# A change to a kernel

A Trainium2 kernel in Tile. Each change is traced through the code before it is run; then its result is given, and at the end why.

## The inputs

From the reference program:

~~~python
D_MODEL = 1024
BATCH = 1
SEQ = 256
DEPTH = 1
D_RNN = 1024
RNN_BLOCKS = 16
RNN_BW = D_RNN // RNN_BLOCKS
CONV_W = 4
LRU_C = 8.0
N_HEADS = 16
N_KV = 4
HEAD_DIM = 64
GROUP = N_HEADS // N_KV
WINDOW = 128
BLOCK_Q = 128
Q_DIM = N_HEADS * HEAD_DIM
KV_DIM = N_KV * HEAD_DIM
N_EXPERTS = 32
TOP_K = 4
D_FF = 1024
SWIGLU_LIMIT = 7.0
SWIGLU_ALPHA = 1.702
MOE_BLOCK = 128
EPS = 1e-6
SPLITS = (D_RNN, D_RNN, Q_DIM, KV_DIM, KV_DIM, D_MODEL, D_MODEL)
D_IN = sum(SPLITS)
kernel_name = "hybrid_rglru_swa_sink_moe_block"
_drawn_inputs = setup_inputs
def setup_inputs(seed: int = 0) -> dict:
    key = jax.random.key(seed)
    ks = jax.random.split(key, 24)
    f32 = jnp.float32
    L = DEPTH
    def nrm(k, shape, scale):
        return jax.random.normal(k, shape, f32) * scale
    def gain(k, shape):
        return 1.0 + 0.05 * jax.random.normal(k, shape, f32)
    u = jax.random.uniform(ks[12], (L, D_RNN), f32, 0.9, 0.999)
    sig = u ** (1.0 / LRU_C)
    rg_lambda = jnp.log(sig) - jnp.log1p(-sig)
    return {
        "x": nrm(ks[0], (BATCH, SEQ, D_MODEL), 1.0),
        "c": nrm(ks[1], (BATCH, D_MODEL), 1.0),
        "w_ada": nrm(ks[2], (L, D_MODEL, 6 * D_MODEL), 0.5 * D_MODEL ** -0.5),
        "b_ada": nrm(ks[3], (L, 6 * D_MODEL), 0.02),
        "norm_pre_mix": gain(ks[4], (L, D_MODEL)),
        "norm_post_mix": gain(ks[5], (L, D_MODEL)),
        "norm_pre_ffn": gain(ks[6], (L, D_MODEL)),
        "norm_post_ffn": gain(ks[7], (L, D_MODEL)),
        "w_in": nrm(ks[8], (L, D_MODEL, D_IN), D_MODEL ** -0.5),
        "b_in": nrm(ks[9], (L, D_IN), 0.02),
        "conv_w": nrm(ks[10], (L, CONV_W, D_RNN), CONV_W ** -0.5),
        "conv_b": nrm(ks[11], (L, D_RNN), 0.02),
        "rg_w_a": nrm(ks[13], (L, RNN_BLOCKS, RNN_BW, RNN_BW), RNN_BW ** -0.5),
        "rg_b_a": nrm(ks[14], (L, D_RNN), 0.02),
        "rg_w_x": nrm(ks[15], (L, RNN_BLOCKS, RNN_BW, RNN_BW), RNN_BW ** -0.5),
        "rg_b_x": nrm(ks[16], (L, D_RNN), 0.02),
        "rg_lambda": rg_lambda,
        "attn_sinks": nrm(ks[17], (L, N_HEADS), 0.5),
        "w_o_rnn": nrm(ks[18], (L, D_RNN, D_MODEL), D_RNN ** -0.5),
        "w_o_attn": nrm(ks[19], (L, Q_DIM, D_MODEL), Q_DIM ** -0.5),
        "w_out": nrm(ks[20], (L, D_MODEL, D_MODEL), D_MODEL ** -0.5),
        "router_w": nrm(ks[21], (L, D_MODEL, N_EXPERTS), D_MODEL ** -0.5),
        "router_b": nrm(ks[22], (L, N_EXPERTS), 0.01),
        "moe_w1": nrm(jax.random.fold_in(ks[23], 0), (L, N_EXPERTS, D_MODEL, 2 * D_FF), D_MODEL ** -0.5),
        "moe_b1": nrm(jax.random.fold_in(ks[23], 1), (L, N_EXPERTS, 2 * D_FF), 0.02),
        "moe_w2": nrm(jax.random.fold_in(ks[23], 2), (L, N_EXPERTS, D_FF, D_MODEL), D_FF ** -0.5),
        "moe_b2": nrm(jax.random.fold_in(ks[23], 3), (L, N_EXPERTS, D_MODEL), 0.02),
    }
def setup_inputs(seed=0):
    import zlib
    import numpy as np
    out = dict(_drawn_inputs(seed))
    spreads = {}
    factors = {'norm_post_ffn': 4.123,
     'rg_b_a': 8.0,
     'rg_b_x': 8.0,
     'attn_sinks': 4.331,
     'router_b': 3.359,
     'moe_b1': 8.0,
     'moe_b2': 8.0}
    for name, (base, spread) in spreads.items():
        noise = np.random.default_rng([zlib.crc32(name.encode()), seed]).standard_normal(out[name].shape)
        drawn = base * np.exp(spread * noise) if base else spread * noise
        out[name] = __import__('jax').numpy.asarray(drawn.astype(out[name].dtype))
    for name, factor in factors.items():
        out[name] = (out[name] * factor).astype(out[name].dtype)
    return out
~~~

## The kernel

This version passes the check below. Parts that the changes do not touch are left out, as marked.

~~~python
import math
from contextlib import ExitStack
import concourse.bass as bass
import concourse.tile as tile
from concourse import mybir
from concourse._compat import with_exitstack
F32 = mybir.dt.float32
F32R = mybir.dt.float32r
I32 = mybir.dt.int32
AF = mybir.ActivationFunctionType
OP = mybir.AluOpType
AX = mybir.AxisListType
ENG = mybir.EngineType
P = 128
D = 1024
S = 256
KC = D // P
NH = 16
E = 32
CAP = 64
ROUNDS = ((0, CAP), (64, 32), (96, 64), (160, 64), (224, 32))
EPS = 1e-6
LIMIT = 7.0
ALPHA = 1.702
RING = 16
AGAIN = 6
NEG = -1.0e30
ADA_WITH = {2: 2, 3: 2, 4: 1, 5: 1, 8: 1, 9: 1, 10: 1, 12: 1, 13: 1, 14: 1, 15: 1, 18: 1, 19: 1, 20: 1}
BIG = 3.0e38
VEC = {}
# ... lines 31 to 36 left out
NVEC = _o
ROWS = {"v": (0, 256), "sink": (256, 16), "rb": (272, 32)}
NROW = 304
@with_exitstack
def tile_hybrid_block(ctx: ExitStack, tc: tile.TileContext, x_in, c, vecs, rows, w_ada, w_g1, w_qk, w_v, w_gate,
                      w_bd, w_or, w_oa, w_o, w_router, w1, b1, w2, b2, out):
    nc = tc.nc
    consts = ctx.enter_context(tc.tile_pool(name="consts", bufs=1))
    big = ctx.enter_context(tc.tile_pool(name="big", bufs=1))
    ring = ctx.enter_context(tc.tile_pool(name="ring", bufs=RING))
    sm = ctx.enter_context(tc.tile_pool(name="sm", bufs=2))
    psum = ctx.enter_context(tc.tile_pool(name="psum", bufs=1, space=bass.MemoryType.PSUM))
    before_experts = ExitStack()
    tmp = before_experts.enter_context(tc.tile_pool(name="tmp", bufs=8))
    ctx.enter_context(tc.manual_schedule())
    def wtile(src, shape, queue=nc.sync):
        t = ring.tile([P] + list(shape), F32, name="w", tag="w")
        queue.dma_start(out=t, in_=src)
        return t
    def rtile(shape, name):
        return ring.tile([P] + list(shape), F32, name=name, tag="w")
    def t2(shape=(512,), parts=P, name="t2"):
        return tmp.tile([parts] + list(shape), F32, name=name, tag="t2")
    def bank(tag, shape=(512,), parts=P):
        return psum.tile([parts] + list(shape), F32, name="bank_" + tag, tag=tag, bufs={"p": 3, "a": 5}[tag])
    x = big.tile([P, 2, D], F32, name="x", tag="x")
# ... lines 63 to 67 left out
    wada = [ring.tile([P, 2, D], F32, name="w", tag="w")]
    for n in range(2):
        nc.sync.dma_start(out=wada[0][:, n], in_=w_ada[0, :, n])
    vec = consts.tile([P, NVEC], F32, name="vec")
    nc.scalar.dma_start(out=vec, in_=vecs)
    def v(name, j=None):
        o, w = VEC[name]
        return vec[:, o:o + w] if j is None else vec[:, o + j:o + j + 1]
    small = consts.tile([P, 8], F32, name="small")
    eps, warm, ssq, nv, den_g = [small[:, i:j] for i, j in ((0, 1), (1, 2), (2, 4), (4, 6), (6, 8))]
# ... lines 78 to 84 left out
    lt = consts.tile([P, 4, 8], F32, name="lt")
# ... lines 86 to 90 left out
    ident = consts.tile([P, P], F32, name="ident")
    nc.vector.tensor_scalar(ident, diff, 0.0, None, op0=OP.is_equal)
    ada = consts.tile([P, 48], F32, name="ada")
    def ada_dot(wt, n, j):
        nc.vector.scalar_tensor_tensor(wt[:, n], wt[:, n], 1.0, sc_, op0=OP.mult, op1=OP.mult,
                                       accum_out=ada[:, j:j + 1])
    def rstd(ss, n):
        r = sm.tile([P, 2], F32, name="rs")
        nc.scalar.activation(r[:, :n], ss, AF.Sqrt, bias=eps, scale=1.0 / D)
        nc.vector.reciprocal(r[:, :n], r[:, :n])
        return r
# ... lines 102 to 112 left out
    scb = consts.tile([P, KC], F32, name="scb")
# ... lines 114 to 117 left out
    am = consts.tile([P, 2, KC], F32, name="am")
    xr = big.tile([P, KC, S + 3], F32, name="xr", tag="A")
    nc.vector.memset(xr[:, :, 0:3], 0.0)
    def split(w, pool=True):
        parts = []
        for h in range(2):
            t = ring.tile([P, 2, D], F32R, name="hl", tag="w")
            c_ = slice(h * D, (h + 1) * D)
            nc.scalar.activation(t[:, 0], w[:, c_], AF.Copy)
            (nc.gpsimd if h and pool else nc.vector).tensor_tensor(t[:, 1], w[:, c_], t[:, 0], op=OP.subtract)
            parts.append((t[:, 0], t[:, 1]))
        return parts
    def mm3(o, w, z, start, stop, **kw):
        nc.tensor.matmul(o, w[1], z[0], start=start, stop=False, **kw)
        nc.tensor.matmul(o, w[0], z[1], start=False, stop=False, **kw)
        nc.tensor.matmul(o, w[0], z[0], start=False, stop=stop, **kw)
    hTh = big.tile([P, KC, S], F32R, name="hTh", tag="h")
    hTl = ring.tile([P, KC, S], F32R, name="hTl", tag="w")
    def split_h(k):
        nc.scalar.activation(hTh[:, k], hT[k], AF.Copy)
        nc.vector.tensor_tensor(hTl[:, k], hT[k], hTh[:, k], op=OP.subtract)
# ... lines 139 to 153 left out
    PLAIN = 1
# ... lines 155 to 182 left out
    iota = consts.tile([P, S], F32, name="iota")
# ... lines 184 to 194 left out
    gr = big.tile([P, KC, S], F32, name="gr", tag="gr")
    qT = big.tile([P, KC, S], F32, name="qT", tag="q")
    kT = big.tile([P, 2, S], F32, name="kT", tag="k")
    vv = big.tile([P, 2, S], F32, name="vv", tag="v")
    nc.vector.tensor_scalar(v("b_q"), v("b_q"), 0.125, None, op0=OP.mult)
    def mm_pair(w, z, mid, late=False):
        b = bank("p", (2, S))
        turns = [(n, k) for n in range(2) for k in range(KC)]
        if late:
            turns.sort(key=lambda nk: nk[1])
        for i, (n, k) in enumerate(turns):
            if i == KC:
                mid()
            mm3(b[:, n], [t[:, k * P:(k + 1) * P] for t in w[n]], [t[:, k] for t in z], k == 0 and (n == 0 or not late),
                k == KC - 1, skip_group_check=True)
        return b
    def mm_v(w, z, mid):
        mid()
        b = bank("p", (2, S))
        for t in range(2):
            for k in range(KC):
                mm3(b[:, t], [u[:, k, t * P:(t + 1) * P] for u in z],
                    [u[:, k % 4 * S:(k % 4 + 1) * S] for u in w[k // 4]], k == 0, k == KC - 1)
        return b
    def ev_k(b):
        for n in range(2):
            nc.scalar.activation(kT[:, n], b[:, n], AF.Identity, bias=v("b_k", n))
    def ev_q(i, b):
        for n in range(2):
            f = 2 * i + n
            nc.scalar.activation(qT[:, f], b[:, n], AF.Identity, bias=v("b_q", f), scale=0.125)
    def ev_v(b):
        nc.vector.tensor_tensor(vv, b, row[:, None, 0:256].to_broadcast([P, 2, S]), op=OP.add)
    mgate = {}
    def ev_gate(i, b):
        if i % 4 == 0:
            mgate[i // 4] = big.tile([P, KC, S], F32, name="mgate", tag="A" if i >= 4 else "sgr")
        for n in range(2):
            f = 2 * (i % 4) + n
            nc.scalar.activation(mgate[i // 4][:, f], b[:, n], AF.Sigmoid if i >= 4 else AF.Identity,
                                 bias=v("b_ga_r" if i >= 4 else "b_ga_a", f))
    late = {}
    def ada_run(j):
        for n in range(2):
            ada_dot(late[j], n, 2 * j + n)
    xcs, U = {}, {}
    def unit(u):
        if u not in U:
            t = rtile((4, 2, S), "rnn")
            U[u] = [t[:, i] for i in range(4)]
        return U[u]
    def conv_start(u):
        xc = xcs[u] = t2((2, S), name="xc")
        for n in range(2):
            f = 2 * u + n
            nc.scalar.activation(xc[:, n], xr[:, f, 0:S], AF.Identity, scale=v("cw0", f), bias=v("cb", f))
    def conv(u):
        xc = xcs[u]
        for n in range(2):
            f = 2 * u + n
            for w in range(1, 4):
                nc.vector.scalar_tensor_tensor(xc[:, n], xr[:, f, w:w + S], v(f"cw{w}", f), xc[:, n],
                                               op0=OP.mult, op1=OP.add)
    def rnn_mm(u):
        xc = xcs[u]
        ba, bx = bank("a", (2, S)), bank("a", (2, S))
        for n in range(2):
            f = 2 * u + n
            for i, b in enumerate((ba, bx)):
                for h in range(2):
                    hs = slice(h * 64, (h + 1) * 64)
                    nc.tensor.matmul(b[hs, n], wbd[hs, i, f], xc[hs, n], start=True, stop=True)
        return ba, bx
    def rnn_gates(u, bb):
        _, r_, i_, a_ = unit(u)
        for n in range(2):
            f = 2 * u + n
            nc.scalar.activation(r_[:, n], bb[0][:, n], AF.Sigmoid, bias=v("rba", f))
            nc.scalar.activation(i_[:, n], bb[1][:, n], AF.Sigmoid, bias=v("rbx", f))
        nc.gpsimd.tensor_tensor(i_, xcs[u], i_, op=OP.mult)
    def gelu(u):
        g = gr[:, 2 * u:2 * u + 2]
        z = unit(u)[0]
        nc.vector.tensor_tensor(z, g, g, op=OP.mult)
        nc.vector.tensor_scalar(z, z, 0.044715, 1.0, op0=OP.mult, op1=OP.add)
        nc.gpsimd.tensor_tensor(z, z, g, op=OP.mult)
    def gelu2(u):
        g, z = gr[:, 2 * u:2 * u + 2], unit(u)[0]
        nc.scalar.activation(z, z, AF.Sigmoid, scale=2.0 * math.sqrt(2.0 / math.pi))
        nc.gpsimd.tensor_tensor(g, z, g, op=OP.mult)
    def decay(u):
        y, r_, i_, a_ = U[u]
        for n in range(2):
            f = 2 * u + n
            nc.scalar.activation(a_[:, n], r_[:, n], AF.Exp, scale=lt[:, 3, f:f + 1])
            nc.scalar.activation(r_[:, n], r_[:, n], AF.Tanh, scale=lt[:, 0, f:f + 1])
    def decay2(u):
        y, r_, i_, a_ = U[u]
        z = t2((2, S))
        nc.vector.tensor_tensor(z, a_, a_, op=OP.mult)
        nc.vector.scalar_tensor_tensor(r_, z, 1.0, r_, op0=OP.add, op1=OP.mult)
    def mult_sqrt(u):
        nc.scalar.activation(U[u][1], U[u][1], AF.Sqrt)
    yr, ya = [], []
    def scan(u):
        y, r_, i_, a_ = U[u]
        nc.vector.memset(r_[:, :, 0:1], 1.0)
        nc.vector.tensor_tensor(i_, i_, r_, op=OP.mult)
        for n in range(2):
            nc.vector.tensor_tensor_scan(y[:, n], a_[:, n], i_[:, n], 0.0, op0=OP.mult, op1=OP.add)
        c_ = slice(2 * u, 2 * u + 2)
        nc.vector.tensor_tensor(y, gr[:, c_], y, op=OP.mult)
    def y_parts(u):
        y, c_ = U[u][0], slice(2 * u, 2 * u + 2)
        if not yr:
            yr.extend(ring.tile([P, KC, S], F32R, name="yr", tag="w") for _ in range(2))
        nc.scalar.activation(yr[0][:, c_], y, AF.Copy)
        nc.vector.tensor_tensor(yr[1][:, c_], y, yr[0][:, c_], op=OP.subtract)
    slopes = [2.0 ** (-8.0 * (h + 1) / NH) for h in range(NH)]
    STEPS = ((0, (0, 1, 2, 3)), (1, (0, 1)), (1, (2, 3)))
    hold, mxs, nms, ess, dens = {}, {}, {}, {}, {}
    def att_mm(pr, st):
        blk, gs = STEPS[st]
        n = P * (blk + 1)
        bb = [bank("a", (len(gs), n)) for _ in range(2)]
        for i, g in enumerate(gs):
            for half in range(2):
                hs = slice(half * 64, (half + 1) * 64)
                nc.tensor.matmul(bb[half][:, i], qT[hs, pr * 4 + g, blk * P:(blk + 1) * P], kT[hs, pr, 0:n],
                                 start=True, stop=True)
        return bb
    def att_tile(pr, half, blk, g0):
        return hold[pr, half][:, blk + g0 // 2].rearrange("p (g n) -> p g n", n=P * (blk + 1))
    def att_max(pr, st, bb):
        if st == 0:
            for half in range(2):
                hold[pr, half] = rtile((3, 512), "att")
            mxs[pr] = sm.tile([P, 2, 8], F32, name="mx")
        blk, gs = STEPS[st]
        n = P * (blk + 1)
        nd = nd0 if blk == 0 else nd1
        for half in range(2):
            t = att_tile(pr, half, blk, gs[0])
            for i, g in enumerate(gs):
                nc.vector.scalar_tensor_tensor(t[:, i], nd[:, :n], slopes[pr * 8 + half * 4 + g], bb[half][:, i],
                                               op0=OP.mult, op1=OP.add)
            nc.vector.tensor_reduce(mxs[pr][:, blk, half * 4 + gs[0]:half * 4 + gs[0] + len(gs)], t, axis=AX.X,
                                    op=OP.max)
        if st == 2:
            skp = row[:, None, 256 + 8 * pr:264 + 8 * pr].to_broadcast([P, 2, 8])
            nms[pr], ess[pr], dens[pr] = [sm.tile([P, 2, 8], F32, name=n_) for n_ in ("nm", "es", "den")]
            nc.vector.tensor_tensor(mxs[pr], mxs[pr], skp, op=OP.max)
            nc.vector.tensor_scalar(nms[pr], mxs[pr], -1.0, None, op0=OP.mult)
            nc.vector.tensor_tensor(ess[pr], nms[pr], skp, op=OP.add)
    def att_exp(pr, half):
        if half == 0:
            nc.scalar.activation(ess[pr], ess[pr], AF.Exp)
        for blk, gs in STEPS:
            t = att_tile(pr, half, blk, gs[0])
            for i, g in enumerate(gs):
                h = half * 4 + g
                nc.scalar.activation(t[:, i], t[:, i], AF.Exp, bias=nms[pr][:, blk, h:h + 1],
                                     accum_out=dens[pr][:, blk, h:h + 1])
    def att_norm(pr, half):
        den = dens[pr][:, :, half * 4:half * 4 + 4]
        nc.vector.tensor_tensor(den, den, ess[pr][:, :, half * 4:half * 4 + 4], op=OP.add)
        nc.vector.reciprocal(den, den)
        for blk, gs in STEPS:
            t = att_tile(pr, half, blk, gs[0])
            nc.gpsimd.tensor_tensor(t, t, den[:, blk, gs[0]:gs[0] + len(gs), None].to_broadcast(list(t.shape)),
                                    op=OP.mult)
    pTs = {}
    def att_turn(pr, blk, kbs):
        for kb in kbs:
            for half in range(2):
                b = bank("a", (4, P))
                for g in range(4):
                    t = att_tile(pr, half, blk, 0 if blk == 0 else g // 2 * 2)
                    gi = g if blk == 0 else g % 2
                    nc.tensor.transpose(b[:, g], t[:, gi, kb * P:(kb + 1) * P], ident)
                pT = pTs[kb, half] = t2((4, P))
                if half == 0:
                    nc.scalar.activation(pT, b, AF.Copy)
                else:
                    nc.vector.tensor_copy(pT, b)
    def att_apply(pr, blk):
        o = bank("a", (4, P))
        for kb in range(blk + 1):
            for half in range(2):
                kv = pr * 2 + half
                nc.tensor.matmul(o[half * 64:(half + 1) * 64], vv[:, kb, kv * 64:(kv + 1) * 64], pTs[kb, half],
                                 start=kb == 0, stop=kb == blk)
        if not ya:
            ya.append(big.tile([P, KC, S], F32R, name="ya", tag="q"))
            ya.append(ring.tile([P, KC, S], F32R, name="ya", tag="w"))
# ... lines 390 to 392 left out
    W = [w_qk[i] for i in range(5)] + [w_v] + [w_gate[i] for i in range(8)]
    W += [w_oa[i] for i in range(4)] + [w_or[i] for i in range(4)] + [w_o[i] for i in range(4)]
    NW = len(W)
    w_in_, whl = {}, {}
    loads, rest = [], [*range(8, 12), *range(16, 20), *range(12, 16), *range(20, 24)]
    for i in range(NW):
        loads.append(("w", i))
        for _ in range(ADA_WITH.get(i - 1, 0)):
            loads.append(("a", rest.pop(0)))
    assert not rest
    def load_until(i):
        while loads and (i is None or ("w", i) in loads or loads[0][0] == "a"):
            kind, m = loads.pop(0)
            if kind == "a":
                late[m] = wtile(w_ada[m], (2, D))
            else:
                w_in_[m] = wtile(W[m], (2048,))
    late_work = []
    def AHEAD(i):
        return 2 if i < 12 else 3 if i < 15 else 4
    def step(i, ev, mid=lambda: None):
        if i + 1 < NW:
            whl[i + 1] = split(w_in_[i + 1], i < 24)
        for f in late_work:
            f()
        load_until(min(i + AHEAD(i), NW - 1))
        z = (hTh, hTl) if i < 14 else ya if i < 18 else yr
        if i >= 22:
            late_work.clear()
            return
        b = mm_v(whl.pop(i), z, mid) if i == 5 else mm_pair(whl.pop(i), z, mid, i in (14, 18))
        late_work[:] = [lambda: ev(b)]
    nxt_ada = [m for _, m in loads if _ == "a"]
    def adas(n=1):
        for _ in range(n):
            ada_run(nxt_ada.pop(0))
    load_until(1)
    row = consts.tile([P, NROW], F32, name="row")
    nc.sync.dma_start(out=cb, in_=w_bd)
    nc.sync.dma_start(out=row, in_=bass.AP(tensor=rows.tensor, offset=rows.offset, ap=[[0, P], [1, NROW]]))
    rw = consts.tile([P, KC, E], F32, name="rw")
    nc.sync.dma_start(out=rw, in_=w_router)
    wbd = cb.rearrange("p (w f n) -> p w f n", w=2, f=KC)
    whl[0] = split(w_in_[0])
# ... lines 437 to 440 left out
    for f in range(8):
        b_ = g1b[4 + f // 2][:, (f % 2) * S:(f % 2 + 1) * S]
        nc.vector.tensor_scalar(gr[:, f], b_, v("b_gr", f), None, op0=OP.add)
    conv_start(0)
    conv_start(1)
# ... lines 446 to 455 left out
    s0 = []
    step(3, lambda b: ev_q(2, b), lambda: s0.append(att_mm(0, 0)))
    rnn_gates(1, bb)
    gelu2(0)
# ... lines 460 to 475 left out
    s1 = []
    step(6, lambda b: ev_gate(0, b), lambda: s1.append(att_mm(1, 1)))
    att_norm(0, 0)
    att_exp(0, 1)
# ... lines 480 to 525 left out
    mg = big.tile([P, KC, S], F32, name="mg", tag="h")
    mgp = []
    def merge_a(i, b):
        c_ = slice(2 * i, 2 * i + 2)
        nc.vector.tensor_tensor(mg[:, c_], mgate[0][:, c_], b, op=OP.mult)
    def merge_r(i, b):
        if not mgp:
            mgp.extend(big.tile([P, KC, S], F32R, name="mgp", tag=tag) for tag in ("sgr", "gr"))
        c_ = slice(2 * i, 2 * i + 2)
        t = t2((2, S))
        nc.vector.tensor_tensor(t, mgate[1][:, c_], b, op=OP.mult)
        nc.vector.tensor_tensor(mg[:, c_], mg[:, c_], t, op=OP.add)
        nc.scalar.activation(mgp[0][:, c_], mg[:, c_], AF.Copy)
        nc.vector.tensor_tensor(mgp[1][:, c_], mg[:, c_], mgp[0][:, c_], op=OP.subtract)
# ... lines 540 to 559 left out
    step(20, lambda b: merge_r(2, b))
    adas()
    step(21, lambda b: merge_r(3, b))
    nc.vector.tensor_tensor(ada[:, 16:48], ada[:, 16:48], vec[:, o_ + 16:o_ + 48], op=OP.add)
    gm, a2, gf, sh2 = ada[:, 16:24], ada[:, 32:40], ada[:, 40:48], ada[:, 24:32]
    nc.vector.tensor_tensor(gm, gm, v("n_post_mix"), op=OP.mult)
    nc.vector.scalar_tensor_tensor(a2, a2, 1.0, v("n_pre_ffn"), op0=OP.add, op1=OP.mult)
    nc.vector.tensor_tensor(gf, gf, v("n_post_ffn"), op=OP.mult)
    def spread(dst, col):
        for i in range(2):
            b = bank("p")
            for n in range(4):
                k = 4 * i + n
                nc.tensor.transpose(b[:, n * P:(n + 1) * P], col[:, k:k + 1].to_broadcast([P, P]), ident)
            nc.scalar.activation(dst(i), b, AF.Copy)
    rws = big.tile([P, 2, D], F32, name="rws", tag="h")
    b2s = [big.tile([E, 512], F32, name="b2s", tag=tag) for tag in ("k", "v")]
    for i in range(2):
        nc.scalar.dma_start(out=b2s[i], in_=b2[:, i * 512:(i + 1) * 512])
    b1s = consts.tile([P, 512], F32, name="b1s")
    nc.scalar.dma_start(out=b1s, in_=b1)
    counts_ = t2((2, P), name="before")
    before, ones = counts_[:, 0], counts_[:, 1]
    nc.gpsimd.iota(before, pattern=[[1, P]], base=0, channel_multiplier=-1, allow_small_or_imprecise_dtypes=True)
    nc.vector.tensor_scalar(before, before, 0.0, None, op0=OP.is_gt)
    nc.vector.memset(ones, 1.0)
    ht = big.tile([P, 2, D], F32, name="ht", tag="q")
    h2T = big.tile([P, 2, KC, P], F32, name="h2T", tag="A")
    lg = consts.tile([P, 2, E + 4], F32, name="lg")
    nc.gpsimd.memset(lg[:, :, E:], -BIG)
    top = consts.tile([P, 2, 8], F32, name="top")
    mk = consts.tile([P, 2, E + 4], F32, name="mk")
    gate = consts.tile([P, 2, E], F32, name="gate")
    gslot = consts.tile([P, 2], F32, name="gslot")
    mask = consts.tile([P, 2, E], F32, name="mask")
    pos = consts.tile([P, 2, E], F32, name="pos")
    sums = consts.tile([P, 2, 4], F32, name="sums")
    cnt = consts.tile([1, E], I32, name="cnt")
    mixb = {(t, h): bank("a") for t in range(2) for h in range(2)}
    def halves(h):
        return slice(h * 512, (h + 1) * 512)
    def w_out(t, ks):
        for k in ks:
            w = whl[22 + k // 2][k % 2]
            for h in range(2):
                mm3(mixb[t, h], [m_[:, k, t * P:(t + 1) * P] for m_ in mgp], [w_[:, halves(h)] for w_ in w], k == 0,
                    k == KC - 1)
    def square(src, t, i):
        j = t2()
        nc.scalar.activation(j, src, AF.Square, accum_out=sums[:, t, i:i + 1])
    def first_half(t, i):
        part = sm.tile([P, 1], F32, name="part")
        nc.vector.tensor_scalar(part, sums[:, t, i:i + 1], 1.0 / D, EPS, op0=OP.mult, op1=OP.add)
        return part
    def rstd2(t, i, part=None):
        part = first_half(t, i) if part is None else part
        r = sm.tile([P, 1], F32, name="rs2")
        nc.scalar.activation(r, sums[:, t, i + 1:i + 2], AF.Sqrt, bias=part, scale=1.0 / D)
        nc.vector.reciprocal(r, r)
        return r
    def residual(t, mid=lambda: None):
        m = [t2() for _ in range(2)]
        for h in range(2):
            square(mixb[t, h], t, h)
            nc.vector.tensor_tensor(m[h], mixb[t, h], rws[:, 0, halves(h)], op=OP.mult)
        mid()
        r = rstd2(t, 0)
        for h in range(2):
            s = halves(h)
            nc.vector.scalar_tensor_tensor(x[:, t, s], m[h], r, x[:, t, s], op0=OP.mult, op1=OP.add)
            square(x[:, t, s], t, 2 + h)
            (nc.gpsimd if h else nc.vector).tensor_tensor(ht[:, t, s], x[:, t, s], rws[:, 1, s], op=OP.mult)
    def norm2(t, mid=lambda: None):
        part = first_half(t, 2)
        mid()
        r = rstd2(t, 2, part)
        nc.vector.tensor_scalar(ht[:, t, halves(0)], ht[:, t, halves(0)], r, None, op0=OP.mult)
        nc.scalar.activation(ht[:, t, halves(1)], ht[:, t, halves(1)], AF.Copy, scale=r)
    def turn_h2(t):
        for h in range(2):
            b = bank("p", (4, P))
            for n in range(4):
                nc.tensor.transpose(b[:, n], ht[:, t, (4 * h + n) * P:(4 * h + n + 1) * P], ident)
            if h == 0:
                nc.vector.tensor_copy(h2T[:, t, 0:4], b)
            else:
                nc.scalar.activation(h2T[:, t, 4:8], b, AF.Copy)
    def shifts():
        b = bank("p", (E,))
        for k in range(KC):
            nc.tensor.matmul(b, sh2[:, k:k + 1].to_broadcast([P, P]), rw[:, k], start=k == 0, stop=k == KC - 1)
        nc.vector.tensor_tensor(row[:, 272:304], row[:, 272:304], b, op=OP.add)
    def logits(t):
        lb = bank("p", (E,))
        for k in range(KC):
            nc.tensor.matmul(lb, h2T[:, t, k], rw[:, k], start=k == 0, stop=k == KC - 1)
        return lb
    def choose(t, lb):
        nc.vector.tensor_tensor(lg[:, t, :E], lb, row[:, 272:304], op=OP.add)
        nc.vector.max(out=top[:, t], in_=lg[:, t, :E])
        nc.vector.tensor_scalar(nv[:, t:t + 1], top[:, t, 0:1], -1.0, None, op0=OP.mult)
        nc.vector.memset(top[:, t, 4:8], -BIG)
        nc.vector.match_replace(out=mk[:, t], in_to_replace=top[:, t], in_values=lg[:, t], imm_value=BIG)
        nc.vector.tensor_scalar(mask[:, t], mk[:, t, :E], 1.0e38, None, op0=OP.is_ge)
    def number(t):
        pb = bank("p", (E,))
        nc.tensor.matmul(pb, before, mask[:, t], start=True, stop=t == 0)
        if t:
            nc.tensor.matmul(pb, ones, mask[:, 0], start=False, stop=True)
        nc.vector.scalar_tensor_tensor(pos[:, t], pb, 1.0, mask[:, t], op0=OP.add, op1=OP.mult)
        nc.vector.tensor_scalar(pos[:, t], pos[:, t], -1.0, None, op0=OP.add)
    def weigh():
        for t in range(2):
            nc.scalar.activation(gate[:, t], lg[:, t, :E], AF.Exp, bias=nv[:, t:t + 1])
        for t in range(2):
            nc.vector.scalar_tensor_tensor(gate[:, t], gate[:, t], 1.0, mask[:, t], op0=OP.mult, op1=OP.mult,
                                           accum_out=den_g[:, t:t + 1])
        nc.vector.reciprocal(den_g, den_g)
        for t in range(2):
            nc.vector.tensor_scalar(gate[:, t], gate[:, t], den_g[:, t:t + 1], None, op0=OP.mult)
    xgs = {}
    def slots(b, t, out):
        nc.vector.tensor_tensor(out, iota[:, None, 0:CAP].to_broadcast([P, 4, CAP]),
                                pos[:, t, 4 * b:4 * b + 4, None].to_broadcast([P, 4, CAP]), op=OP.is_equal)
    def gather(b, i, ts=range(2), ps=None):
        if b not in xgs:
            pms = t3("pm", (2, 4, CAP))
            for t in range(2):
                slots(b, t, pms[:, t])
            xgs[b] = (big.tile([P, KC, 4, CAP], F32, name="xg", tag="A" if b % 2 else "gr"), pms)
        xg, pms = xgs[b]
        if ps is None:
            ps = bank("p", (2, 4 * CAP))
        for n in range(2):
            f = 2 * i + n
            for t in ts:
                nc.tensor.matmul(ps[:, n], ht[:, t, f * P:(f + 1) * P], pms[:, t].rearrange("p a b -> p (a b)"),
                                 start=t == 0 and n == 0 if len(ts) == 1 else t == 0, stop=t == 1,
                                 skip_group_check=len(ts) == 1)
        if ts[-1] == 1:
            for n in range(2):
                f = 2 * i + n
                nc.scalar.activation(xg[:, f].rearrange("p e s -> p (e s)"), ps[:, n], AF.Identity, bias=sh2[:, f:f + 1])
        return ps
    for i in range(22, 26):
# ... lines 705 to 708 left out
        if i == 22:
            shifts()
            spread(lambda i: rws[:, 0, halves(i)], gm)
        if i == 23:
            spread(lambda i: rws[:, 1, halves(i)], a2)
            nc.scalar.activation(warm, eps, AF.Sqrt)
    order = [(E // 2 + i) % E for i in range(E)]
    b0 = order[0] // 4
    pm0 = t2((2, 4, CAP))
    w_out(0, range(4, 8))
    residual(0)
# ... lines 720 to 727 left out
    turn_h2(1)
    pss = [gather(b0, 0, (0,), bank("a", (2, 4 * CAP)))]
    lb = logits(1)
    pss += [gather(b0, 1, (0,), bank("a", (2, 4 * CAP)))]
    choose(1, lb)
    number(1)
    pss += [gather(b0, i, (0,), bank("a", (2, 4 * CAP))) for i in range(2, 4)]
    slots(b0, 1, pm0[:, 1])
    nb = bank("p", (E,), 1)
    for t in range(2):
        nc.tensor.matmul(nb, ones[:, 0:1], mask[:, t], start=t == 0, stop=t == 1)
    nc.vector.tensor_copy(cnt, nb)
    low = min(order[:AGAIN])
    most = consts.tile([1, 1], I32, name="most")
    nc.vector.tensor_reduce(most, cnt[:, low:low + AGAIN], axis=AX.X, op=OP.max)
    xgs[b0] = (big.tile([P, KC, 4, CAP], F32, name="xg", tag="A" if b0 % 2 else "gr"), pm0)
    before_experts.close()
    tmp2 = ctx.enter_context(tc.tile_pool(name="tmp2", bufs=1))
    def t3(tag, shape=(512,)):
        return tmp2.tile([P] + list(shape), F32, name=tag, tag=tag, bufs=1)
    def shape(r):
        s0, w = ROUNDS[r]
        return s0, w, P // w, D // (P // w)
    def gather1(e, r):
        s0, w, q_, n_ = shape(r)
        pms = t3("s", (2, w))
        for t in range(2):
            nc.vector.tensor_scalar(pms[:, t], iota[:, s0:s0 + w], pos[:, t, e:e + 1], None, op0=OP.is_equal)
        ps = bank("p", (n_,))
        for t in range(2):
            for q in range(q_):
                nc.tensor.matmul(ps[q * w:(q + 1) * w], pms[:, t], ht[:, t, q * n_:(q + 1) * n_], start=t == 0, stop=t == 1)
        xs = t3("ys", (n_,))
        nc.scalar.activation(xs, ps, AF.Copy)
        j_ = n_ // P
        xg = t3("aT", (j_, q_, w))
        nc.vector.tensor_tensor(xg, turned(xs).rearrange("p j (q s) -> p j q s", q=q_),
                                sh2.rearrange("p (q j) -> p j q", q=q_)[:, :, :, None].to_broadcast([P, j_, q_, w]),
                                op=OP.add)
        return xg
    def first(e, xk, w1t, ks=range(KC), bb=None, r=0):
        _, w, q_, n_ = shape(r)
        bb = bb or (bank("a"), bank("a"))
        for k in ks:
            if k == KC - 1:
                for i, o in enumerate(bb):
                    for q in range(q_):
                        c0 = 4 * e + 2 * i + q * n_ // 512
                        nc.tensor.matmul(o[q * w:(q + 1) * w, :n_], ident[:, c0:c0 + 1].to_broadcast([P, w]),
                                         b1s[:, q * n_ % 512:q * n_ % 512 + n_], start=False, stop=False)
            for i, o in enumerate(bb):
                for q in range(q_):
                    c0 = i * D + q * n_
                    nc.tensor.matmul(o[q * w:(q + 1) * w, :n_], xk(k), w1t[k][:, c0:c0 + n_], start=k == 0,
                                     stop=k == KC - 1)
        return bb
    def swiglu(bb, r=0):
        n_ = shape(r)[3]
        g, l = [b[:, :n_] for b in bb]
        gl, s, li = t3("gl", (n_,)), t3("s", (n_,)), t3("ys" if r else "li", (n_,))
        nc.vector.tensor_scalar(gl, g, LIMIT, None, op0=OP.min)
        nc.scalar.activation(s, gl, AF.Sigmoid, scale=ALPHA)
        nc.vector.tensor_scalar(li, l, LIMIT, -LIMIT, op0=OP.min, op1=OP.max)
        nc.vector.scalar_tensor_tensor(li, li, 1.0, gl, op0=OP.add, op1=OP.mult)
        nc.vector.tensor_tensor(li, li, s, op=OP.mult)
        return li
    def turned(li):
        n = li.shape[-1] // P
        ps = bank("p", (n, P))
        for j in range(n):
            nc.tensor.transpose(ps[:, j], li[:, j * P:(j + 1) * P], ident)
        return ps
    def turn(li, aT):
        nc.scalar.activation(aT, turned(li), AF.Copy)
    def marks(e, r):
        s0, w, q_, _ = shape(r)
        pg = t3("pg1" if r else "pg", (2, q_, w))
        for t in range(2):
            nc.vector.tensor_scalar(pg[:, t], iota[:, None, s0:s0 + w].to_broadcast([P, q_, w]), pos[:, t, e:e + 1], None,
                                    op0=OP.is_equal)
        return pg
    def spots(e, pg, r=0):
        ps = bank("p", (S + 1,))
        for t in range(2):
            nc.tensor.transpose(ps[:, t * P:(t + 1) * P], pg[:, t].rearrange("p a b -> p (a b)"), ident)
        for t in range(2):
            nc.tensor.matmul(ps[:, S:], pg[:, t].rearrange("p a b -> p (a b)"), gate[:, t, e:e + 1], start=t == 0,
                             stop=t == 1)
        G = tmp2.tile([P, S], F32R, name="G", tag="G1" if r else "G", bufs=1)
        nc.scalar.activation(G, ps[:, :S], AF.Copy)
        g = gslot[:, r > 0:(r > 0) + 1]
        nc.vector.tensor_copy(g, ps[:, S:])
        return G, g
    def second(aT, w2t, G, ks=range(KC), y=None, r=0):
        _, w, q_, n_ = shape(r)
        y = y or bank("a")
        j_ = n_ // P
        for k in ks:
            lhs = aT[:, k % j_, k // j_ * w:(k // j_ + 1) * w]
            for q in range(q_):
                nc.tensor.matmul(y[q * w:(q + 1) * w, :n_], lhs, w2t[k // 2][:, k % 2, q * n_:(q + 1) * n_],
                                 start=k == 0, stop=k == KC - 1)
        if ks[-1] < KC - 1:
            return y
        hi, lo = [tmp2.tile([P, n_], F32R, name="ys", tag=tag, bufs=1) for tag in ("ys", "gl")]
        nc.scalar.activation(hi, y[:, :n_], AF.Copy, scale=G[1])
        nc.vector.scalar_tensor_tensor(lo, y[:, :n_], G[1], hi, op0=OP.mult, op1=OP.subtract)
        return hi, lo
    def combine(G, ys, r=0):
        _, w, q_, n_ = shape(r)
        for t in range(2):
            for q in range(q_):
                b, qs = bank("p", (n_,)), slice(q * w, (q + 1) * w)
                for i in (1, 0):
                    nc.tensor.matmul(b, G[0][qs, t * P:(t + 1) * P], ys[i][qs], start=i == 1, stop=i == 0)
                d = ff[:, t, q * n_:(q + 1) * n_]
                nc.vector.tensor_tensor(d, d, b, op=OP.add)
    def gates_turned():
        ps = bank("p", (S,), E)
        for t in range(2):
            nc.tensor.transpose(ps[:, t * P:(t + 1) * P], gate[:, t], ident)
        gT = t3("pm", (S,))
        nc.vector.tensor_copy(gT[:E], ps)
        return gT
    def bias2(gT):
        for t in range(2):
            for h in range(2):
                b = bank("p")
                nc.tensor.matmul(b, gT[:E, t * P:(t + 1) * P], b2s[h], start=True, stop=True)
                nc.scalar.activation(ff[:, t, halves(h)], b, AF.Copy)
    engines = [ENG.PE, ENG.Activation, ENG.DVE]
    def more(n, r, body):
        with tc.If(n > ROUNDS[r][0]):
            body(r)
            if r + 1 < len(ROUNDS):
                more(n, r + 1, body)
    def w1_load(e, spaces=()):
        ts = []
        for k in range(KC):
            if k < KC - len(spaces):
                ts.append(wtile(w1[e, k], (2 * D,)))
            else:
                t = big.tile([P, 2 * D], F32, name="w", tag=spaces[k - KC])
                nc.sync.dma_start(out=t, in_=w1[e, k])
                ts.append(t)
        return ts
    def w2_load(e):
        return [wtile(w2[e, k], (2, D)) for k in range(4)]
    def first_more(e, r, w1t):
        if r == 1:
            spare[:] = [bank("a"), bank("a")]
        x1 = gather1(e, r)
        first(e, lambda k: x1[:, k % x1.shape[1], k // x1.shape[1]], w1t, bb=spare, r=r)
        turn(swiglu(spare, r), held[e % 2, r])
    def second_more(e, r, w2t):
        G = spots(e, marks(e, r), r)
        combine(G, second(held[e % 2, r], w2t, G, r=r), r)
    held, act, num, w1ts, w2ts, spare = {}, {}, {}, {}, {}, []
    e = order[0]
    w1ts[e] = w1_load(e)
    bb = None
    xk = lambda e: lambda k: xgs[e // 4][0][:, k, e % 4]
    gather(b0, 0, (1,), pss[0])
    gather(b0, 1, (1,), pss[1])
    bb = first(e, xk(e), w1ts[e], range(0, 2))
    gather(b0, 2, (1,), pss[2])
    bb = first(e, xk(e), w1ts[e], range(2, 4), bb)
    gather(b0, 3, (1,), pss[3])
    bb = first(e, xk(e), w1ts[e], range(4, 8), bb)
    weigh()
    act[e] = swiglu(bb)
    def note(e):
        num[e] = nc.values_load(cnt[:, e:e + 1], engines=engines, min_val=0, max_val=S,
                                skip_runtime_bounds_check_because="a count of the tokens")
    for n in range(1, E - 1):
        p_, e = order[n - 1], order[n]
        if n == 1:
            gT = gates_turned()
        pg = marks(p_, 0)
        w1ts[e] = w1_load(e, ("sgr", "h", "A") if n == 1 else ())
        bb = first(e, xk(e), w1ts[e])
        if n >= AGAIN:
            note(e)
            more(num[e], 1, lambda r: first_more(e, r, w1ts[e]))
        w2ts[p_] = w2_load(p_)
        aT = t3("aT", (4, P))
        turn(act[p_], aT)
        G = spots(p_, pg)
        act[e] = swiglu(bb)
        if n == 1:
            ff = big.tile([P, 2, D], F32, name="ff", tag="h")
            bias2(gT)
            halls = [big.tile([P, 4, P], F32, name="held", tag=tag) for tag in "kv"]
            hall = big.tile([P, 4, 4, P], F32, name="held", tag="sgr")
            halls += [hall[:, i] for i in range(4)]
            for i in range(2):
                held.update({(i, 2): halls[i], (i, 3): halls[2 + i], (i, 1): halls[4 + i][:, 0:2],
                             (i, 4): halls[4 + i][:, 2:4]})
        if n > AGAIN:
            more(num[p_], 1, lambda r: second_more(p_, r, w2ts[p_]))
        ys = second(aT, w2ts[p_], G)
        if n < E - 4:
            for i in (0, 1) if n == 1 else (n % 4,):
                gather(order[n - n % 4 + 4] // 4, i)
        combine(G, ys)
    p_, e = order[-2:]
    w2ts[p_], w1ts[e], w2ts[e] = w2_load(p_), w1_load(e), w2_load(e)
    pg = marks(p_, 0)
    aT = t3("aT", (4, P))
    turn(act[p_], aT)
    G = spots(p_, pg)
    more(num[p_], 1, lambda r: second_more(p_, r, w2ts[p_]))
    combine(G, second(aT, w2ts[p_], G))
    gfr = rtile((2, 512), "gfr")
    spread(lambda i: gfr[:, i], gf)
    pg = marks(e, 0)
    bb = first(e, xk(e), w1ts[e])
    note(e)
    more(num[e], 1, lambda r: first_more(e, r, w1ts[e]))
    act[e] = swiglu(bb)
    every = engines + [ENG.SP]
    some = nc.values_load(most, engines=every, min_val=0, max_val=S,
                          skip_runtime_bounds_check_because="a count of the tokens")
    with tc.If(some > CAP):
        wt = [rtile((2, D), "w") for _ in range(KC - 1)]
        wt.append(big.tile([P, 2, D], F32, name="w", tag="A" if order[-1] // 4 % 2 == 0 else "gr"))
        flat = [t.rearrange("p a b -> p (a b)") for t in wt]
        for f in order[:AGAIN]:
            again = nc.values_load(cnt[:, f:f + 1], engines=every, min_val=0, max_val=S,
                                   skip_runtime_bounds_check_because="a count of the tokens")
            with tc.If(again > CAP):
                for k in range(KC):
                    nc.scalar.dma_start(out=flat[k], in_=w1[f, k])
                first_more(f, 1, flat)
                more(again, 2, lambda r: first_more(f, r, flat))
                for k in range(4):
                    nc.scalar.dma_start(out=wt[k], in_=w2[f, k])
                second_more(f, 1, wt)
                more(again, 2, lambda r: second_more(f, r, wt))
    aT = t3("aT", (4, P))
    turn(act[e], aT)
    G = spots(e, pg)
    more(num[e], 1, lambda r: second_more(e, r, w2ts[e]))
    nc.scalar.activation(warm, eps, AF.Sqrt)
    ys = second(aT, w2ts[e], G)
    osr = rtile((2, 512), "os")
    os = {(0, 0): t3("li"), (0, 1): t3("pm"), (1, 0): osr[:, 0], (1, 1): osr[:, 1]}
    combine(G, ys)
    for t in range(2):
        for h in range(2):
            j = t3("gl" if h else "s")
            nc.scalar.activation(j, ff[:, t, halves(h)], AF.Square, accum_out=sums[:, t, h:h + 1])
    for t, h in ((0, 0), (0, 1), (1, 0)):
        nc.gpsimd.tensor_tensor(os[t, h], ff[:, t, halves(h)], gfr[:, h], op=OP.mult)
    for t in range(2):
        pass
    nc.vector.tensor_tensor(os[1, 1], ff[:, 1, halves(1)], gfr[:, 1], op=OP.mult)
    for t in range(2):
        r = rstd2(t, 0)
        for h in range(2):
            o = os[t, h]
            nc.vector.scalar_tensor_tensor(o, o, r, x[:, t, halves(h)], op0=OP.mult, op1=OP.add)
            nc.sync.dma_start(out=out[t * P:(t + 1) * P, halves(h)], in_=o)
def kernel(**inputs):
    import numpy as np
    import concourse.bacc as bacc
    from concourse.bass_utils import run_bass_kernel_spmd
    a = {k: np.asarray(z)[0] if k != "c" else np.asarray(z) for k, z in inputs.items()}
    def cols(z):
        return z.reshape(-1, P).T
    heads = []
    for pr in range(2):
        for g in range(4):
            heads += [8 * pr + g, 8 * pr + 4 + g]
    perm = np.concatenate([np.arange(h * 64, h * 64 + 64) for h in heads])
    w_in, b_in = a["w_in"], a["b_in"]
    cut = np.cumsum([0, D, D, D, 256, 256, D, D])
    wi = [w_in[:, cut[i]:cut[i + 1]] for i in range(7)]
    bi = [b_in[cut[i]:cut[i + 1]] for i in range(7)]
    wi[2], bi[2] = wi[2][:, perm], bi[2][perm]
    def pairs(w):
        n = w.shape[1] // 256
        return w.reshape(KC, P, n, 2, P).transpose(2, 1, 3, 0, 4)
    ada_order = [j for k in range(8) for j in (k, 8 + k)] + list(range(16, 48))
    w_ada = a["w_ada"].T.reshape(48, P, D)[ada_order].reshape(24, 2, P, D).transpose(0, 2, 1, 3)
    vecs = np.concatenate([cols(z) for z in (
        a["b_ada"], a["norm_pre_mix"], a["norm_post_mix"], a["norm_pre_ffn"], a["norm_post_ffn"],
        bi[0], bi[1], bi[2], bi[3], bi[5], bi[6], a["conv_w"][0], a["conv_w"][1], a["conv_w"][2], a["conv_w"][3],
        a["conv_b"], a["rg_b_a"], a["rg_b_x"], a["rg_lambda"])], axis=1)
    rows = np.concatenate([bi[4], a["attn_sinks"], a["router_b"]])[None]
    bd = np.stack([a[n].reshape(KC, 2, 64, 64).transpose(1, 2, 0, 3).reshape(P, KC, 64)
                   for n in ("rg_w_a", "rg_w_x")], axis=1).reshape(P, D)
    apart = lambda z: np.concatenate([z[..., 0::2], z[..., 1::2]], axis=-1)
    arrays = {
        "x": a["x"].reshape(2, P, D).transpose(1, 0, 2),
        "c": a["c"],
        "vecs": vecs,
        "rows": rows,
        "w_ada": w_ada,
        "w_g1": np.concatenate([wi[0], wi[1]], axis=1).reshape(KC, P, 2048),
        "w_qk": np.concatenate([pairs(wi[3]), pairs(wi[2])], axis=0),
        "w_v": wi[4].reshape(KC, P, S).transpose(1, 0, 2),
        "w_gate": np.concatenate([pairs(wi[6]), pairs(wi[5])], axis=0),
        "w_bd": bd,
        "w_or": pairs(a["w_o_rnn"]),
        "w_oa": pairs(a["w_o_attn"][perm]),
        "w_o": a["w_out"].reshape(4, 2, P, D).transpose(0, 2, 1, 3).reshape(4, P, 2 * D),
        "w_router": a["router_w"].reshape(KC, P, E).transpose(1, 0, 2),
        "w1": apart(a["moe_w1"]).reshape(E, KC, P, 2 * D),
        "b1": apart(a["moe_b1"]).reshape(4 * E, 512),
        "w2": a["moe_w2"].reshape(E, 4, 2, P, D).transpose(0, 1, 3, 2, 4),
        "b2": a["moe_b2"],
    }
    arrays = {f"in_{k}_dram": np.ascontiguousarray(z) for k, z in arrays.items()}
    nc = bacc.Bacc("TRN2", target_bir_lowering=False, num_devices=1)
    args = [nc.dram_tensor(k, z.shape, F32, kind="ExternalInput").ap() for k, z in arrays.items()]
    args.append(nc.dram_tensor("out_0_dram", (S, D), F32, kind="ExternalOutput").ap())
    with tile.TileContext(nc) as tc:
        tile_hybrid_block(tc, *args)
    r = run_bass_kernel_spmd(nc, [arrays], core_ids=[0])
    return r.results[0]["out_0_dram"][None]
~~~

## The check

Each version is built for the chip and then run in the instruction-level simulator with its race detector on. The run must end, and the outputs must be finite and agree with the reference within bounds. A version can fail by a data race, a semaphore race, a deadlock, NaN or inf, wrong values, a read of memory that it has not written, or a refusal by the build. The simulator fills memory that was never written with NaN and refuses most reads of bytes that still belong to an earlier tile. Tile gives a tile its slot at its first write; tiles of one tag take their slots in the order in which the code first writes them, while other ready work may be reordered; a deadlock over slots is found when the kernel is built.

## Change 1, to the kernel above

~~~diff
--- before.py
+++ after.py
@@ -590,7 +590,7 @@
     top = consts.tile([P, 2, 8], F32, name="top")
     mk = consts.tile([P, 2, E + 4], F32, name="mk")
     gate = consts.tile([P, 2, E], F32, name="gate")
-    gslot = consts.tile([P, 2], F32, name="gslot")
+    gslot = consts.tile([P, 3], F32, name="gslot")
     mask = consts.tile([P, 2, E], F32, name="mask")
     pos = consts.tile([P, 2, E], F32, name="pos")
     sums = consts.tile([P, 2, 4], F32, name="sums")
@@ -806,16 +806,17 @@
             nc.vector.tensor_scalar(pg[:, t], iota[:, None, s0:s0 + w].to_broadcast([P, q_, w]), pos[:, t, e:e + 1], None,
                                     op0=OP.is_equal)
         return pg
-    def spots(e, pg, r=0):
+    def spots(e, pg, r=0, tag=None):
         ps = bank("p", (S + 1,))
         for t in range(2):
             nc.tensor.transpose(ps[:, t * P:(t + 1) * P], pg[:, t].rearrange("p a b -> p (a b)"), ident)
         for t in range(2):
             nc.tensor.matmul(ps[:, S:], pg[:, t].rearrange("p a b -> p (a b)"), gate[:, t, e:e + 1], start=t == 0,
                              stop=t == 1)
-        G = tmp2.tile([P, S], F32R, name="G", tag="G1" if r else "G", bufs=1)
+        i = 2 if tag else int(r > 0)
+        G = tmp2.tile([P, S], F32R, name="G", tag=tag or ("G", "G1")[i], bufs=1)
         nc.scalar.activation(G, ps[:, :S], AF.Copy)
-        g = gslot[:, r > 0:(r > 0) + 1]
+        g = gslot[:, i:i + 1]
         nc.vector.tensor_copy(g, ps[:, S:])
         return G, g
     def second(aT, w2t, G, ks=range(KC), y=None, r=0):
@@ -931,13 +932,11 @@
                 gather(order[n - n % 4 + 4] // 4, i)
         combine(G, ys)
     p_, e = order[-2:]
-    w2ts[p_], w1ts[e], w2ts[e] = w2_load(p_), w1_load(e), w2_load(e)
+    w1ts[e], w2ts[p_], w2ts[e] = w1_load(e), w2_load(p_), w2_load(e)
     pg = marks(p_, 0)
-    aT = t3("aT", (4, P))
+    aT = t3("pm", (4, P))
     turn(act[p_], aT)
     G = spots(p_, pg)
-    more(num[p_], 1, lambda r: second_more(p_, r, w2ts[p_]))
-    combine(G, second(aT, w2ts[p_], G))
     gfr = rtile((2, 512), "gfr")
     spread(lambda i: gfr[:, i], gf)
     pg = marks(e, 0)
@@ -945,6 +944,7 @@
     note(e)
     more(num[e], 1, lambda r: first_more(e, r, w1ts[e]))
     act[e] = swiglu(bb)
+    nc.scalar.activation(warm, eps, AF.Sqrt)
     every = engines + [ENG.SP]
     some = nc.values_load(most, engines=every, min_val=0, max_val=S,
                           skip_runtime_bounds_check_because="a count of the tokens")
@@ -964,30 +964,31 @@
                     nc.scalar.dma_start(out=wt[k], in_=w2[f, k])
                 second_more(f, 1, wt)
                 more(again, 2, lambda r: second_more(f, r, wt))
-    aT = t3("aT", (4, P))
-    turn(act[e], aT)
-    G = spots(e, pg)
+    aT_e = t3("aT", (4, P))
+    turn(act[e], aT_e)
+    G_e = spots(e, pg, tag="li")
+    more(num[p_], 1, lambda r: second_more(p_, r, w2ts[p_]))
+    combine(G, second(aT, w2ts[p_], G))
     more(num[e], 1, lambda r: second_more(e, r, w2ts[e]))
-    nc.scalar.activation(warm, eps, AF.Sqrt)
-    ys = second(aT, w2ts[e], G)
-    osr = rtile((2, 512), "os")
-    os = {(0, 0): t3("li"), (0, 1): t3("pm"), (1, 0): osr[:, 0], (1, 1): osr[:, 1]}
-    combine(G, ys)
+    fb = {(t, h): bank("a") for t in range(2) for h in range(2)}
+    for (t, h), b in fb.items():
+        nc.tensor.matmul(b, ident, ff[:, t, halves(h)], start=True, stop=False, skip_group_check=True)
+    ys = second(aT_e, w2ts[e], G_e)
+    for i in range(2):
+        for (t, h), b in fb.items():
+            qs = slice(h * CAP, (h + 1) * CAP)
+            nc.tensor.matmul(b, G_e[0][qs, t * P:(t + 1) * P], ys[i][qs], start=False, stop=i == 1, skip_group_check=True)
+    os, junk = [rtile((2, 2, 512), n_) for n_ in ("os", "junk")]
+    rs = []
     for t in range(2):
         for h in range(2):
-            j = t3("gl" if h else "s")
-            nc.scalar.activation(j, ff[:, t, halves(h)], AF.Square, accum_out=sums[:, t, h:h + 1])
-    for t, h in ((0, 0), (0, 1), (1, 0)):
-        nc.gpsimd.tensor_tensor(os[t, h], ff[:, t, halves(h)], gfr[:, h], op=OP.mult)
-    for t in range(2):
-        pass
-    nc.vector.tensor_tensor(os[1, 1], ff[:, 1, halves(1)], gfr[:, 1], op=OP.mult)
-    for t in range(2):
-        r = rstd2(t, 0)
+            nc.scalar.activation(junk[:, t, h], fb[t, h], AF.Square, accum_out=sums[:, t, h:h + 1])
+            nc.vector.tensor_tensor(os[:, t, h], fb[t, h], gfr[:, h], op=OP.mult)
+        rs.append(rstd2(t, 0))
         for h in range(2):
-            o = os[t, h]
-            nc.vector.scalar_tensor_tensor(o, o, r, x[:, t, halves(h)], op0=OP.mult, op1=OP.add)
-            nc.sync.dma_start(out=out[t * P:(t + 1) * P, halves(h)], in_=o)
+            o = os[:, t, h]
+            nc.vector.scalar_tensor_tensor(o, o, rs[t], x[:, t, halves(h)], op0=OP.mult, op1=OP.add)
+            (nc.scalar if t and h else nc.sync).dma_start(out=out[t * P:(t + 1) * P, halves(h)], in_=o)
 def kernel(**inputs):
     import numpy as np
     import concourse.bacc as bacc
~~~

### Trace

1. The hunks.
- Hunk 1: `gslot` grows from [P, 2] to [P, 3] in `consts`.
- Hunk 2: `spots` takes `tag`; with a tag it uses column 2 of `gslot` and puts `G` under that `tmp2` tag.
- Hunk 3: load order in the ring tag "w" becomes w1(e), w2(p_), w2(e); `aT` of `p_` moves to tag "pm"; `second_more`, `second` and `combine` of `p_` leave this place.
- Hunk 4: the `warm` Sqrt moves before `tc.If(some > CAP)`.
- Hunk 5: `aT_e` (tag "aT"), `G_e` (tag "li"); the work of `p_` runs after the `If`; four "a" banks `fb` seeded from `ff` by an fp32 identity matmul; `os`, `junk` in the ring; the last store issued from `nc.scalar`.

2. Names. `order` = 16..31, 0..15, so `p_` = 14, `e` = 15. Loop trip n = 30 made `act[14]` (tag "li"), `num[14]` and, through `first_more(14, ...)`, `held[0, r]`. Lines 705 to 708 and 720 to 727 are left out; nothing below rests on them.

3. Ring slots, RING = 16. Tiles that are now alive across the `If`: `w2ts[14]` (4, read by `second(aT, w2ts[p_], G)` after it), `w2ts[15]` (4), `gfr` (1). Inside: `wt = [rtile(...) for _ in range(KC - 1)]` takes 7. Total 4 + 4 + 1 + 7 = 16. The old total was 4 + 1 + 7 = 12. `w1ts[15]` (8) is last read in `first_more`, before the `If`. The count fits exactly, with nothing spare.
Before the `If`: w1(15) 8 + 4 + 4 = 16 slots, then `gfr`, whose first write is the ScalarE copy in `spread`. All 16 tiles before it are written first by code order. Which can be freed? Only `w1ts[15]`: both `w2ts` sets are read after the `If`.

4. When is `w1ts[15]` released? Its readers are `first(e, xk(e), w1ts[e])` and `more(num[e], 1, lambda r: first_more(e, r, w1ts[e]))`. In code order:
- `spread(...)`: 4 transposes to bank "p", ScalarE copy into `gfr[:, 0]`, 4 transposes, copy into `gfr[:, 1]`;
- `marks`, `first` on TensorE;
- the `tc.If(n > 64)` block, which reads all eight `w1ts[15]` tiles on TensorE and also holds ScalarE work (`xs` copy, Sigmoid, `turn`).
A tile is released after all its accessors, so each of the eight waits for that `If` block, not merely for `first`.

5. Compare the old code with the same count. It also loaded 16 tiles: w2(14), w1(15), w2(15). There `combine(G, second(aT, w2ts[p_], G))` stood before `gfr`, so four slots were freed by work earlier in code order and `gfr` took one. That removed block was the only release ahead of `gfr`. Now `gfr` is the 17th live tile, and its slot comes only from work written after it.

6. Can reordering save it? The question is whether the `gfr` copies can slip behind the `first_more` block.
- An `If` block is scheduled as one unit, and instructions inside cannot interleave with those outside; `gfr`'s writes are traced in the stretch of code before it.
- The kernel runs under `tc.manual_schedule()`. The name is not relied on.
- If the copies keep their place on ScalarE: the Trainium skill, "PSUM — Partial Sum Buffer", states that the ScalarE queue is strict FIFO. The copy into `gfr[:, 0]` waits for a slot; the slot waits for the `If` block's reads of `w1ts[15]`; the block contains ScalarE instructions queued behind that copy. This is a cycle.
- If ready work may pass the copies: `first` can run, since it needs "a" banks only. Inside the block `gather1` needs "p" banks; two of three are held by `spread` until the copies read them, one is free: `ps`, read by the `xs` copy, then `turned(xs)`, which can reuse it. Whether the banks alone would block is not settled here. Escape needs the two copies to be moved across a whole conditional block, from the straight code before it to the code after it. No later ring tile is written before `wt`, so tag order would allow that, but likely the copies stay in the stretch before the block, which cannot finish without the slot.
The printed lines show a slot wait with no release ahead of it; a slot deadlock is found at build.

7. `tmp2` tags, one slot each. "pm": the last `gather` in the loop is at n < 28, `pms` of block 3, read by gathers n = 24..27; `aT` takes the slot after that. It is held until after the `If`; no `t3("pm")` remains in between, as `os` left that tag. "aT" is thereby free for `xg` in `gather1`, and `aT_e` is made after all of them; `second_more` uses `held`, not "aT". "G" is held across the `If`, where `spots` with r > 0 uses "G1". "li": `act[14]` is read by `turn`, `act[15]` follows, `turn(act[e], aT_e)` reads it, then `G_e` (1024 bytes in a 2048 slot) is written. "pg": `marks(e, 0)` waits for `spots(p_, pg)`, earlier. No cycle here.

8. `gslot`. Column 0 holds the gate of 14 until its `second`; column 1 serves r > 0; column 2 is written in `spots(e, pg, tag="li")` before `second(aT_e, ...)` reads it. Without the third column 15 would overwrite 14; `i = 2 if tag` closes that.

9. `held[0, r]`. `first_more(14, r)` wrote it at n = 30. It is read by `second_more(14, r)`, now after the `If(some > CAP)`. Inside, `first_more(f, ...)` for f = 16, 18, 20 writes `held[f % 2, r]` = `held[0, r]`. Values go wrong only if expert 14 and one of those both exceed 64 tokens; the mean is 256 × 4 / 32 = 32. A data-dependent fault, met only at run time.

10. PSUM "a", 5 banks. `fb` takes 4, `y` in `second` the fifth; `bb` and `spare` were last read earlier. Each `fb` bank gets `start=True` once, then two accumulations of `G_e[qs]` × `ys[i][qs]`, K = 64 rows at partition 0 or 64, one row tile per bank after the seed, 512 columns. The sum equals `ff` + hi + lo, as `combine` gave. ScalarE and VectorE both read `fb[t, h]`; Tile serializes two engines on one bank. GpSimd no longer appears, so no illegal PSUM operand; the `tensor_tensor` has one PSUM input.

11. Tail. `os`, `junk` are 8192 bytes each, the ring slot size; `wt` and `w2ts` are released by then. `sums[:, t, 0:2]` is written before `rstd2(t, 0)`. Each `os[:, t, h]` is written before its store.

12. Weighing. First met is the ring shortage of steps 3 to 6: `gfr` is the 17th tile and the only releasable tiles, `w1ts[15]`, are read by a later conditional block. It does not depend on data and shows at build. The `held[0, r]` overwrite ranks below, being conditional on counts. The remaining doubt is a scheduler that defers the `gfr` copies past the block. The forecast is a deadlock over ring slots.

Verdict before the run: it deadlocks (chance of passing: 14 in 100).

### Result

The version deadlocked.

~~~text
DeadlockException: Deadlock detected!
Tile gfr_22013 (needed by I-22019, InstActivation from kernel.py::574) is waiting for a slot of tag 'w' of pool 'ring' (bufs=16); all of that tag's slots are held by w_21963, w_21965, w_21967, w_21969, w_21971, w_21973, w_21975, w_21977, w_21979, w_21981, w_21983, w_21985, w_21987, w_21989, w_21991, w_21993.
If the tiles on a line above must be live at the same time, raise bufs= for their tag or give some of them another tag.
  line 1046, in kernel: with tile.TileContext(nc) as tc:
~~~

## Trying a fix

Steps 3 to 6 found it: `gfr_22013` wants a 17th slot while the sixteen `w_` tiles hold `bufs=16`, and `w1ts[15]` is released only behind it. Writing `gfr` after `first_more` suffices; both `second_more` calls go before the `If`, mending step 9's `held` overwrite, for expert 15 too.

~~~diff
--- before.py
+++ after.py
@@ -938,6 +938,4 @@
     turn(act[p_], aT)
     G = spots(p_, pg)
-    gfr = rtile((2, 512), "gfr")
-    spread(lambda i: gfr[:, i], gf)
     pg = marks(e, 0)
     bb = first(e, xk(e), w1ts[e])
@@ -945,4 +943,8 @@
     more(num[e], 1, lambda r: first_more(e, r, w1ts[e]))
     act[e] = swiglu(bb)
+    gfr = rtile((2, 512), "gfr")
+    spread(lambda i: gfr[:, i], gf)
+    more(num[p_], 1, lambda r: second_more(p_, r, w2ts[p_]))
+    more(num[e], 1, lambda r: second_more(e, r, w2ts[e]))
     nc.scalar.activation(warm, eps, AF.Sqrt)
     every = engines + [ENG.SP]
@@ -968,7 +970,5 @@
     turn(act[e], aT_e)
     G_e = spots(e, pg, tag="li")
-    more(num[p_], 1, lambda r: second_more(p_, r, w2ts[p_]))
     combine(G, second(aT, w2ts[p_], G))
-    more(num[e], 1, lambda r: second_more(e, r, w2ts[e]))
     fb = {(t, h): bank("a") for t in range(2) for h in range(2)}
     for (t, h), b in fb.items():
~~~

All readers of `w1ts[15]` now precede the `gfr` copies, so eight slots come free; `gfr` takes one and `wt` seven, exactly 16 with both `w2ts` sets. The moved `second_more` calls use tags "pg1", "G1", "ys" and "gl", idle there. The remaining risk is the untested tail that the deadlock hid: the full-height fp32 seed followed by 64-row accumulations in one bank of `fb`. A pass is more likely than not. Chance of passing: 77 in 100.

The patched version passed the check.

The run confirms that `gfr`, written after `first_more`, gets a slot; the patched version was not run on a chip. The patch cures the fault for the check. It gives up the change's deferral of `second_more` for expert 14 past `tc.If(some > CAP)`, and moves expert 15's forward too. By the slot count, moving the `gfr` lines alone would have sufficed. The `held` mend rests on the order in the code; no run tests it alone.

## Why change 1 failed

A tile beyond the slots of its tag waits until a holder's last reader is done, and here that reader was written after the waiting copy. The rule comes from the code and the message; that the copy is not deferred past the conditional block is inferred from the result. Before the change, `combine(G, second(aT, w2ts[p_], G))` preceded the `gfr` lines, and its `second` freed four slots.

On a chip. The build stops while the instructions are being ordered, so no program exists and nothing reaches a chip.

The trace in hindsight. Step 5 decided it, with the count and the late readers of steps 3 and 4. The result settles the doubt of steps 6 and 12: the `gfr` copies were not deferred past the `first_more` block. Step 6 rested partly on an inference about whether the copies stay before the `If` block under `tc.manual_schedule()`, and the message does not print the cycle. Beside the `held[0, r]` of step 9, `held[1, r]` of expert 15 could be overwritten in the same way by f = 17, 19, 21 before `second_more(e, r, w2ts[e])` read it, and that was already so in the kernel before the change. In the patched version both reads come before those writes in the code.

To carry over. When a change postpones the last readers of tiles of one tag, count the live tiles of that tag at each later first write against `bufs`. A slot whose last reader is written after that first write, here in a `tc.If` block, counts as free only if that reader can run before the write.
